# Reordering of the start-up phase on Scalar, Vector and GpSimd: mem norm halves, early epsilon constant, table preloads, and where rope, lambda and x-norm work sits among the weight splits

A Trainium2 kernel in raw Bass, reviewed for correctness before it was run.

## The reference

~~~python
import math
import jax
import jax.numpy as jnp
from jax import lax
import numpy as np
D_MODEL = 2048
BATCH = 1
SEQ = 256
DEPTH = 2
N_A_LAYERS = DEPTH // 2
N_B_LAYERS = DEPTH - N_A_LAYERS
Q_BLOCK = 128
ROPE_THETA = 10000.0
NORM_EPS = 1e-6
MLA_HEADS = 12
MLA_NOPE_DIM = 128
MLA_ROPE_DIM = 64
MLA_V_DIM = 128
Q_LORA_RANK = 512
KV_LORA_RANK = 512
DIFF_HEADS = 6
DIFF_HEAD_DIM = 128
DIFF_V_DIM = 2 * DIFF_HEAD_DIM
MEM_TOKENS = 256
MEM_HEADS = 4
MEM_HEAD_DIM = 128
D_FF = 5632
CONV_WIDTH = 3
A_IN_WIDTH = Q_LORA_RANK + KV_LORA_RANK + MLA_ROPE_DIM + MEM_HEADS * MEM_HEAD_DIM
B_IN_WIDTH = DIFF_HEADS * 2 * DIFF_HEAD_DIM + MEM_HEADS * MEM_HEAD_DIM
A_OUT_WIDTH = MLA_HEADS * MLA_V_DIM + MEM_HEADS * MEM_HEAD_DIM
B_OUT_WIDTH = DIFF_HEADS * DIFF_V_DIM + MEM_HEADS * MEM_HEAD_DIM
SHARED_KV_WIDTH = DIFF_HEADS * (2 * DIFF_HEAD_DIM + DIFF_V_DIM)
kernel_name = 'hybrid_mla_diffattn_yoco_convffn'
def rms_norm(x, gain):
    xf = x.astype(jnp.float32)
    xf = xf * lax.rsqrt(jnp.mean(xf * xf, axis=-1, keepdims=True) + NORM_EPS)
    return xf.astype(x.dtype) * gain
def rope(x, pos):
    dh = x.shape[-1]
    half = dh // 2
    inv_freq = jnp.exp(-math.log(ROPE_THETA) * jnp.arange(half, dtype=jnp.float32) * (2.0 / dh))
    ang = pos.astype(jnp.float32)[..., None] * inv_freq
    cos = jnp.cos(ang)[:, :, None, :]
    sin = jnp.sin(ang)[:, :, None, :]
    xf = x.astype(jnp.float32)
    x1, x2 = xf[..., :half], xf[..., half:]
    return jnp.concatenate([x1 * cos - x2 * sin, x2 * cos + x1 * sin], axis=-1).astype(x.dtype)
def _to_blocks(q):
    b, s = q.shape[:2]
    return jnp.moveaxis(q.reshape((b, s // Q_BLOCK, Q_BLOCK) + q.shape[2:]), 1, 0)
def _from_blocks(o):
    nb, b = o.shape[:2]
    return jnp.moveaxis(o, 0, 1).reshape((b, nb * Q_BLOCK) + o.shape[3:])
def _causal_mask(blk, s):
    q_pos = blk * Q_BLOCK + jnp.arange(Q_BLOCK)
    return jnp.arange(s)[None, :] <= q_pos[:, None]
def causal_attention(q, k, v, scale):
    s = k.shape[1]
    def one_block(args):
        blk, q_blk = args
        sc = jnp.einsum('bqhd,bkhd->bhqk', q_blk, k).astype(jnp.float32) * scale
        sc = jnp.where(_causal_mask(blk, s), sc, -jnp.inf)
        p = jax.nn.softmax(sc, axis=-1).astype(v.dtype)
        return jnp.einsum('bhqk,bkhd->bqhd', p, v)
    nb = s // Q_BLOCK
    return _from_blocks(lax.map(one_block, (jnp.arange(nb), _to_blocks(q))))
def differential_attention(q1, q2, k1, k2, v, lam, scale):
    s = k1.shape[1]
    def one_block(args):
        blk, q1_blk, q2_blk = args
        mask = _causal_mask(blk, s)
        s1 = jnp.einsum('bqhd,bkhd->bhqk', q1_blk, k1).astype(jnp.float32) * scale
        s2 = jnp.einsum('bqhd,bkhd->bhqk', q2_blk, k2).astype(jnp.float32) * scale
        p = (jax.nn.softmax(jnp.where(mask, s1, -jnp.inf), axis=-1)
             - lam * jax.nn.softmax(jnp.where(mask, s2, -jnp.inf), axis=-1))
        return jnp.einsum('bhqk,bkhd->bqhd', p.astype(v.dtype), v)
    nb = s // Q_BLOCK
    return _from_blocks(lax.map(one_block, (jnp.arange(nb), _to_blocks(q1), _to_blocks(q2))))
def memory_attention(q_mem, mem, mem_gain, w_mem_kv):
    b, s = q_mem.shape[:2]
    m = mem.shape[1]
    q = q_mem.reshape(b, s, MEM_HEADS, MEM_HEAD_DIM)
    kv = (rms_norm(mem, mem_gain) @ w_mem_kv).reshape(b, m, MEM_HEADS, 2 * MEM_HEAD_DIM)
    k, v = kv[..., :MEM_HEAD_DIM], kv[..., MEM_HEAD_DIM:]
    sc = jnp.einsum('bshd,bmhd->bhsm', q, k).astype(jnp.float32) * (MEM_HEAD_DIM ** -0.5)
    p = jax.nn.softmax(sc, axis=-1).astype(v.dtype)
    return jnp.einsum('bhsm,bmhd->bshd', p, v).reshape(b, s, MEM_HEADS * MEM_HEAD_DIM)
def mla_mixer(h, positions, mem, w_in, q_norm, w_uq, kv_norm, w_ukv, mem_norm, w_mem_kv, w_o):
    b, s = h.shape[:2]
    proj = h @ w_in
    i0 = Q_LORA_RANK
    i1 = i0 + KV_LORA_RANK
    i2 = i1 + MLA_ROPE_DIM
    q_lat, kv_lat, k_pe, q_mem = proj[..., :i0], proj[..., i0:i1], proj[..., i1:i2], proj[..., i2:]
    q = (rms_norm(q_lat, q_norm) @ w_uq).reshape(b, s, MLA_HEADS, MLA_NOPE_DIM + MLA_ROPE_DIM)
    q = jnp.concatenate([q[..., :MLA_NOPE_DIM], rope(q[..., MLA_NOPE_DIM:], positions)], axis=-1)
    kv = (rms_norm(kv_lat, kv_norm) @ w_ukv).reshape(b, s, MLA_HEADS, MLA_NOPE_DIM + MLA_V_DIM)
    k_pe = rope(k_pe[:, :, None, :], positions)
    k = jnp.concatenate([kv[..., :MLA_NOPE_DIM],
                         jnp.broadcast_to(k_pe, (b, s, MLA_HEADS, MLA_ROPE_DIM))], axis=-1)
    v = kv[..., MLA_NOPE_DIM:]
    o_main = causal_attention(q, k, v, (MLA_NOPE_DIM + MLA_ROPE_DIM) ** -0.5)
    o_main = o_main.reshape(b, s, MLA_HEADS * MLA_V_DIM)
    o_mem = memory_attention(q_mem, mem, mem_norm, w_mem_kv)
    return jnp.concatenate([o_main, o_mem], axis=-1) @ w_o
def shared_kv(x, positions, gain, w_kv):
    b, s = x.shape[:2]
    kv = (rms_norm(x, gain) @ w_kv).reshape(b, s, DIFF_HEADS, 2 * DIFF_HEAD_DIM + DIFF_V_DIM)
    k1 = rope(kv[..., :DIFF_HEAD_DIM], positions)
    k2 = rope(kv[..., DIFF_HEAD_DIM:2 * DIFF_HEAD_DIM], positions)
    v = kv[..., 2 * DIFF_HEAD_DIM:]
    return k1, k2, v
def diff_mixer(h, positions, mem, k1, k2, v, w_in, lq1, lk1, lq2, lk2, subln,
               mem_norm, w_mem_kv, w_o, lambda_init):
    b, s = h.shape[:2]
    proj = h @ w_in
    nq = DIFF_HEADS * 2 * DIFF_HEAD_DIM
    q = proj[..., :nq].reshape(b, s, DIFF_HEADS, 2 * DIFF_HEAD_DIM)
    q1 = rope(q[..., :DIFF_HEAD_DIM], positions)
    q2 = rope(q[..., DIFF_HEAD_DIM:], positions)
    lam = (jnp.exp(jnp.sum(lq1.astype(jnp.float32) * lk1.astype(jnp.float32)))
           - jnp.exp(jnp.sum(lq2.astype(jnp.float32) * lk2.astype(jnp.float32)))
           + lambda_init)
    o = differential_attention(q1, q2, k1, k2, v, lam, DIFF_HEAD_DIM ** -0.5)
    o = (rms_norm(o, subln) * (1.0 - lambda_init)).reshape(b, s, DIFF_HEADS * DIFF_V_DIM)
    o_mem = memory_attention(proj[..., nq:], mem, mem_norm, w_mem_kv)
    return jnp.concatenate([o, o_mem], axis=-1) @ w_o
def conv_ffn(h, w_in, conv_w, conv_b, w_out):
    s = h.shape[1]
    u = h @ w_in
    up = jnp.pad(u, ((0, 0), (CONV_WIDTH - 1, 0), (0, 0)))
    c = conv_b
    for j in range(CONV_WIDTH):
        c = c + conv_w[j] * up[:, j:j + s]
    g, val = c[..., :D_FF], c[..., D_FF:]
    return (jax.nn.gelu(g, approximate=True) * val) @ w_out
def setup_inputs(seed: int = 0) -> dict:
    key = jax.random.key(seed)
    keys = list(jax.random.split(key, 48))
    f32 = jnp.float32
    def nxt():
        return keys.pop()
    def dense(shape, fan_in):
        return jax.random.normal(nxt(), shape, f32) * (fan_in ** -0.5)
    def gain(shape):
        return 1.0 + 0.05 * jax.random.normal(nxt(), shape, f32)
    def small(shape, scale):
        return scale * jax.random.normal(nxt(), shape, f32)
    na, nb = N_A_LAYERS, N_B_LAYERS
    x = jax.random.normal(nxt(), (BATCH, SEQ, D_MODEL), f32)
    mem = jax.random.normal(nxt(), (BATCH, MEM_TOKENS, D_MODEL), f32)
    offsets = jax.random.randint(nxt(), (BATCH, 1), 0, 4096, dtype=jnp.int32)
    positions = (offsets + jnp.arange(SEQ, dtype=jnp.int32)[None, :]).astype(jnp.int32)
    return {
        'x': x,
        'mem': mem,
        'positions': positions,
        'a_attn_norm_pre': gain((na, D_MODEL)),
        'a_w_in': dense((na, D_MODEL, A_IN_WIDTH), D_MODEL),
        'a_q_norm': gain((na, Q_LORA_RANK)),
        'a_w_uq': dense((na, Q_LORA_RANK, MLA_HEADS * (MLA_NOPE_DIM + MLA_ROPE_DIM)), Q_LORA_RANK),
        'a_kv_norm': gain((na, KV_LORA_RANK)),
        'a_w_ukv': dense((na, KV_LORA_RANK, MLA_HEADS * (MLA_NOPE_DIM + MLA_V_DIM)), KV_LORA_RANK),
        'a_mem_norm': gain((na, D_MODEL)),
        'a_w_mem_kv': dense((na, D_MODEL, MEM_HEADS * 2 * MEM_HEAD_DIM), D_MODEL),
        'a_w_o': dense((na, A_OUT_WIDTH, D_MODEL), A_OUT_WIDTH),
        'a_attn_norm_post': gain((na, D_MODEL)),
        'shared_kv_norm': gain((D_MODEL,)),
        'shared_w_kv': dense((D_MODEL, SHARED_KV_WIDTH), D_MODEL),
        'b_attn_norm_pre': gain((nb, D_MODEL)),
        'b_w_in': dense((nb, D_MODEL, B_IN_WIDTH), D_MODEL),
        'b_lambda_q1': small((nb, DIFF_HEAD_DIM), 0.1),
        'b_lambda_k1': small((nb, DIFF_HEAD_DIM), 0.1),
        'b_lambda_q2': small((nb, DIFF_HEAD_DIM), 0.1),
        'b_lambda_k2': small((nb, DIFF_HEAD_DIM), 0.1),
        'b_subln': gain((nb, DIFF_V_DIM)),
        'b_mem_norm': gain((nb, D_MODEL)),
        'b_w_mem_kv': dense((nb, D_MODEL, MEM_HEADS * 2 * MEM_HEAD_DIM), D_MODEL),
        'b_w_o': dense((nb, B_OUT_WIDTH, D_MODEL), B_OUT_WIDTH),
        'b_attn_norm_post': gain((nb, D_MODEL)),
        'ffn_norm_pre': gain((DEPTH, D_MODEL)),
        'ffn_w_in': dense((DEPTH, D_MODEL, 2 * D_FF), D_MODEL),
        'ffn_conv_w': dense((DEPTH, CONV_WIDTH, 2 * D_FF), CONV_WIDTH),
        'ffn_conv_b': small((DEPTH, 2 * D_FF), 0.01),
        'ffn_w_out': dense((DEPTH, D_FF, D_MODEL), D_FF),
        'ffn_norm_post': gain((DEPTH, D_MODEL)),
    }
def reference(x, mem, positions,
              a_attn_norm_pre, a_w_in, a_q_norm, a_w_uq, a_kv_norm, a_w_ukv,
              a_mem_norm, a_w_mem_kv, a_w_o, a_attn_norm_post,
              shared_kv_norm, shared_w_kv,
              b_attn_norm_pre, b_w_in, b_lambda_q1, b_lambda_k1, b_lambda_q2, b_lambda_k2,
              b_subln, b_mem_norm, b_w_mem_kv, b_w_o, b_attn_norm_post,
              ffn_norm_pre, ffn_w_in, ffn_conv_w, ffn_conv_b, ffn_w_out, ffn_norm_post):
    k1 = k2 = v = None
    for layer in range(DEPTH):
        if layer < N_A_LAYERS:
            i = layer
            mix = mla_mixer(rms_norm(x, a_attn_norm_pre[i]), positions, mem,
                            a_w_in[i], a_q_norm[i], a_w_uq[i], a_kv_norm[i], a_w_ukv[i],
                            a_mem_norm[i], a_w_mem_kv[i], a_w_o[i])
            x = x + rms_norm(mix, a_attn_norm_post[i])
        else:
            j = layer - N_A_LAYERS
            if j == 0:
                k1, k2, v = shared_kv(x, positions, shared_kv_norm, shared_w_kv)
            lambda_init = 0.8 - 0.6 * math.exp(-0.3 * layer)
            mix = diff_mixer(rms_norm(x, b_attn_norm_pre[j]), positions, mem, k1, k2, v,
                             b_w_in[j], b_lambda_q1[j], b_lambda_k1[j], b_lambda_q2[j], b_lambda_k2[j],
                             b_subln[j], b_mem_norm[j], b_w_mem_kv[j], b_w_o[j], lambda_init)
            x = x + rms_norm(mix, b_attn_norm_post[j])
        f = conv_ffn(rms_norm(x, ffn_norm_pre[layer]), ffn_w_in[layer], ffn_conv_w[layer],
                     ffn_conv_b[layer], ffn_w_out[layer])
        x = x + rms_norm(f, ffn_norm_post[layer])
    return x
_drawn_inputs = setup_inputs
def setup_inputs(seed=0):
    import zlib
    import numpy as np
    out = dict(_drawn_inputs(seed))
    spreads = {}
    factors = {'b_attn_norm_pre': 3.885,
     'b_lambda_k2': 22.491,
     'b_mem_norm': 8.0,
     'ffn_conv_b': 4.755,
     'shared_kv_norm': 7.012,
     'b_lambda_q1': 7.459,
     'b_lambda_k1': 3.29,
     'b_subln': 23.281}
    for name, (base, spread) in spreads.items():
        noise = np.random.default_rng([zlib.crc32(name.encode()), seed]).standard_normal(out[name].shape)
        drawn = base * np.exp(spread * noise) if base else spread * noise
        out[name] = jnp.asarray(drawn.astype(out[name].dtype))
    for name, factor in factors.items():
        out[name] = (out[name] * factor).astype(out[name].dtype)
    return out
~~~

## The kernel before

This version passed the check below.

Parts that the change does not touch are left out, as marked.

~~~python
import math
from contextlib import ExitStack
import numpy as np
import concourse.bass as bass
from concourse import mybir
P = 128
F32 = mybir.dt.float32
F32R = mybir.dt.float32r
BF16 = mybir.dt.bfloat16
I32 = mybir.dt.int32
ALU = mybir.AluOpType
ACT = mybir.ActivationFunctionType
AX = mybir.AxisListType.X
S = 256
M = 256
TT = S // P
D = 2048
KC = D // P
AH, NOPE, RD = 12, 128, 64
LORA = 512
BH, HD, VD = 6, 128, 256
MH = 4
F = 5632
FC = F // P
EPS = 1e-6
LAMBDA_INIT = 0.8 - 0.6 * math.exp(-0.3)
THETA = 10000.0
SCALE_A = float(NOPE + RD) ** -0.5
SCALE_B = float(HD) ** -0.5
NEG = -3.0e38
R = 4
HOLD = R
AHEAD = 3
CUT = 7
DSTEPS = KC // 2
LSTEPS = LORA // P // 2
FSTEPS = FC // 2
FJ = F // 512
MEMA, MEMA_T = 0, 0
MEMB, MEMB_T = MEMA + 2 * DSTEPS, MEMA_T + 2
QLAT, QLAT_T = MEMB + 2 * DSTEPS, MEMB_T + 2
KVLAT, KVLAT_T = QLAT + DSTEPS, QLAT_T + 1
KVW = LORA + RD
QMEM, QMEM_T = KVLAT + KC, KVLAT_T + 1
UQ, UQ_T = QMEM + DSTEPS, QMEM_T + 1
UKV, UKV_T = UQ + 6 * LSTEPS, UQ_T + 6
OA, OA_T = UKV + 6 * LSTEPS, UKV_T + 6
IN0, IN0_T = OA + 4 * DSTEPS, OA_T + 4
OUT0, OUT0_T = IN0 + 2 * FJ * DSTEPS, IN0_T + 2 * FJ
SKV, SKV_T = OUT0 + 4 * FSTEPS, OUT0_T + 4
BQ, BQ_T = SKV + BH * DSTEPS, SKV_T + BH
OB, OB_T = BQ + 4 * DSTEPS, BQ_T + 4
IN1, IN1_T = OB + 4 * DSTEPS, OB_T + 4
OUT1, OUT1_T = IN1 + 2 * FJ * DSTEPS, IN1_T + 2 * FJ
STEPS, TILES = OUT1 + 4 * FSTEPS, OUT1_T + 4
GROUPS = [("C", 3), ("N", 8), ("N", 8), ("N", 2), ("N", 2), ("C", 1), ("C", 6), ("N", 8),
# ... lines 57 to 59 left out
GAIN_ROWS = {}
# ... lines 61 to 65 left out
N_GAIN = _row
MEM_CHUNK = KC - MH
N_SMALL, N_ROPE = 2, 2 + TT
ROUND = 1.5 * 2.0 ** 23
TWO_PI = (6.28125, float(np.float32(np.round((2 * math.pi - 6.28125) * 2 ** 20) / 2 ** 20)), None)
TWO_PI = TWO_PI[:2] + (2 * math.pi - TWO_PI[0] - TWO_PI[1],)
SIN_MAX = 3.1415925
SUB_BANKS = (4, 5, 2 - 2 * (OB_T % 2), 3 - 2 * (OB_T % 2), 6, 7)
# ... lines 74 to 77 left out
def program(nc, x_in, mem_in, positions, inv_freq, w, vec, out):
    with ExitStack() as ctx:
        sem = lambda name: ctx.enter_context(nc.semaphore(name))
# ... lines 81 to 83 left out
        KB = 1024
# ... lines 85 to 98 left out
        mTb_lo = at("mTb_lo", [P, KC, M], F32R, H0 + 48 * KB)
        mem = at("mem", [P, 2, D], F32, H0 + 64 * KB)
        gain_rows = at("gain_rows", [P, P], F32, H0 + 80 * KB)
        conv_rows = at("conv_rows", [2 * FC, 2, 4, P], F32, H0 + 81 * KB)
# ... lines 103 to 115 left out
        qmT_a = at("qmT_a", [P, MH, S], F32, H0 + 60 * KB)
        kmT_a = at("kmT_a", [P, MH, M], F32, H0 + 64 * KB)
        vm_a = at("vm_a", [P, 2, MH, P], F32, H0 + 68 * KB)
        qpT = at("qpT", [P, AH // 2, S], F32, H0 + 72 * KB)
        kpT = at("kpT", [P, S], F32, H0 + 78 * KB)
# ... lines 121 to 144 left out
        stat = at("stat", [P, 4, 8], F32, m + 4096)
        ssp = at("ssp", [P, 2, 8], F32, m + 4224)
        nrm = at("nrm", [P, 8], F32, m + 4288)
        osum = at("osum", [P, 3, 12], F32, m + 4320)
        neglam = at("neglam", [P, 4], F32, m + 4480)
        eps = at("eps", [P, 1], F32, m + 4512)
        pos_i = at("pos_i", [P, TT], I32, m + 4544)
        pos_f = at("pos_f", [P, TT], F32, m + 4576)
        assert m + 4608 + base <= 229344
        ps = ctx.enter_context(nc.psum_tensor("ps", [P, 8, 512], F32))
        w_landed = [sem(f"w_landed{k}") for k in range(R)]
        small_landed = sem("small_landed")
        rope_landed = sem("rope_landed")
        mem_landed = [sem(f"mem_landed{t}") for t in range(2)]
        x_landed = [sem(f"x_landed{t}") for t in range(TT)]
        gain_landed = sem("gain_landed")
        out_stored = sem("out_stored")
        hi_ready = sem("hi_ready")
        lo_ready = sem("lo_ready")
        step_used = sem("step_used")
        first_bank_done = sem("first_bank_done")
        bank_squared = sem("bank_squared")
        pair_act = sem("pair_act")
        pair_dve = sem("pair_dve")
        consts_ready = sem("consts_ready")
        pool_step = sem("pool_step")
        tr_ready = sem("tr_ready")
        tr_copied = sem("tr_copied")
        tr_hi = sem("tr_hi")
        tr_lo = sem("tr_lo")
        sq_ready = sem("sq_ready")
        sq_dve = sem("sq_dve")
        ss_ready = sem("ss_ready")
        std_ready = sem("std_ready")
        diag_ready = sem("diag_ready")
        x_piece = sem("x_piece")
        raw_ready = sem("raw_ready")
# ... lines 182 to 202 left out
        ITEMS_A = [("mla", h) for h in range(AH)] + [("mem", h) for h in range(MH)]
        ITEMS_B = [("diff", h) for h in range(BH)] + [("mem", h) for h in range(MH)]
# ... lines 205 to 207 left out
        def _(sp):
# ... lines 209 to 214 left out
            def tile(s0, name, steps, n0, per=0, i=None, width=512, first=0):
                cols = slice(n0, n0 + width) if i is None else bass.ds(n0, width)
                for k in range(steps):
                    c = (first + 2 * k) % (2 * steps)
                    load(s0 + k, view[name][:, c:c + 2, cols], per, i, 2 * width)
                    if s0 + k == MEMA + R - 1:
                        for t in range(TT):
                            sp.dma_start(x[:, t, :], x_in[t * P:(t + 1) * P, :])\
                                .then_inc(x_landed[t], 16)
            for t in range(2):
                sp.dma_start(mem[:, t, :], mem_in[t * P:(t + 1) * P, :]).then_inc(mem_landed[t], 16)
            for j in range(2):
                tile(MEMA + j * DSTEPS, "a_w_mem_kv", DSTEPS, 512 * j)
            for j in range(2):
                tile(MEMB + j * DSTEPS, "b_w_mem_kv", DSTEPS, 512 * j)
            tile(QLAT, "a_w_in", DSTEPS, 0)
            for c in range(KC):
# ... lines 232 to 255 left out
                with sp.Fori(0, 2) as i:
                    for j in range(2):
                        tile(s_out + j * FSTEPS, f"ffn_w_out{layer}", FSTEPS,
                             i * 1024 + 512 * j, 2 * FSTEPS, i)
            for q in range(4):
                sp.wait_ge(x_piece, 12 + q + 1)
                t, half = q // 2, q % 2
                sp.dma_start(out[t * P:(t + 1) * P, half * 1024:(half + 1) * 1024],
                             x[:, t, half * 1024:(half + 1) * 1024]).then_inc(out_stored, 16)
            sp.wait_ge(out_stored, 64)
        @blk.gpsimd
        def _(pool):
            nc.gpsimd.memset(ident[:, :], 0.0).then_inc(pool_step, 1)
            nc.gpsimd.memset(ident_b[:, :], 0.0).then_inc(pool_step, 1)
            nc.gpsimd.memset(mask_b[:, :], 0.0).then_inc(pool_step, 1)
            pool.wait_ge(pool_step, 3)
            for t in (ident, ident_b):
                nc.gpsimd.affine_select(out=t[:, :], in_=t[:, :], compare_op=ALU.not_equal,
                                        fill=1.0, base=0, pattern=[[-1, P]], channel_multiplier=1)\
                    .then_inc(consts_ready, 1)
            nc.gpsimd.affine_select(out=mask_b[:, :], in_=mask_b[:, :], compare_op=ALU.is_ge,
                                    fill=NEG, base=0, pattern=[[-1, P]], channel_multiplier=1)\
                .then_inc(consts_ready, 1)
            nc.gpsimd.memset(eps[:, :], EPS).then_inc(consts_ready, 1)
            pool.wait_ge(tr_copied, 3)
            pool.wait_ge(trig_ready, 1)
            pool.wait_ge(lam_prod, 1)
            pool.dma_start(gain_o[:, :], vec["a_post"].partition_broadcast(P))\
                .then_inc(gain_landed, 16)
            for k, (name, dst, step) in enumerate((("ffn_post0", gain_f, OUT0),
                                                   ("b_post", gain_o, OUT0),
                                                   ("ffn_post1", gain_f, OUT1))):
                if dst is gain_f:
                    pool.wait_ge(step_used, step)
                else:
                    pool.wait_ge(step_used, SKV)
                pool.dma_start(dst[:, :], vec[name].partition_broadcast(P)).then_inc(gain_landed, 16)
        @blk.tensor
        def _(pe):
# ... lines 295 to 298 left out
            def product(s0, steps, tile_no, xhi, xlo, parts, width=512, chunks=2, per=0, i=None,
# ... lines 300 to 305 left out
                for k, parts_now in turns:
# ... lines 307 to 312 left out
                    for c in range(chunks):
# ... lines 314 to 318 left out
                        for mode, bank, o0, on, tok, cols in parts_now:
                            dst = ps[:, bank if bank >= 4 else pair + bank, o0:o0 + on]
                            first = n_ch == 0 and bank not in seen
                            seen.add(bank)
                            last = n_ch == steps * chunks - 1
                            a_hi, a_lo = xhi[:, ch, tok], xlo[:, ch, tok]
# ... lines 325 to 336 left out
            whole = lambda n: (lambda a: a[:, 0:n])
            every = slice(0, S)
            tok_t = [slice(0, P), slice(P, S)]
            def n_parts(width=512):
                return [("N", t, 0, width, tok_t[t], whole(width)) for t in range(TT)]
# ... lines 342 to 402 left out
            def attend(items, km, vm, first_item):
# ... lines 404 to 441 left out
                def transposes(t):
# ... lines 443 to 447 left out
                    dst = ps[:, 4 + t % 2, :]
                    if kind == "mem":
                        moves = [(256 * q + P * k, 256 * k + P * q) for q in range(2) for k in range(2)]
                    else:
# ... lines 452 to 455 left out
                def outputs(t):
# ... lines 457 to 461 left out
                    dst = ps[:, 6 + t % 2, :]
                    if kind == "mem":
                        for k in range(2):
                            mm = nc.tensor.matmul(dst[:, 0:S], vm[:, k, h, :],
# ... lines 466 to 483 left out
                for t in range(lead):
                    scores(t)
                for t in range(n + 1):
                    if t + lead < n:
                        scores(t + lead)
                    if t < n:
                        transposes(t)
                    if t >= 1:
                        outputs(t - 1)
                items_done[0] += n
            pair_count = [0]
            pe.wait_ge(small_landed, 16 * N_SMALL)
            pe.wait_ge(consts_ready, 4)
            nc.tensor.transpose(ps[:, 4, 0:N_GAIN], gain_rows[0:N_GAIN, :],
                                ident[0:N_GAIN, 0:N_GAIN]).then_inc(tr_ready, 1)
            for layer in range(2):
                for k in range(4):
                    mm = nc.tensor.transpose(ps[:, 5 + layer, 88 * k:88 * (k + 1)],
                                             conv_rows[:, layer, k, :], ident[0:2 * FC, 0:2 * FC])
                mm.then_inc(tr_ready, 1)
            done["C"] = 3
            norm_product(mem, 1, MEMA, DSTEPS, MEMA_T, mTa_hi, mTa_lo, kv_parts())
            product(MEMA + DSTEPS, DSTEPS, MEMA_T + 1, mTa_hi, mTa_lo, kv_parts())
            product(MEMB, DSTEPS, MEMB_T, mTb_hi, mTb_lo, kv_parts())
            phase_free()
            pe.wait_ge(diag_ready, 2)
            base_n = done["N"]
            def x_group(g):
                if g >= 4:
                    pe.wait_ge(tr_lo, base_n + g - 3)
                norm_group(x, g)
            product(MEMB + DSTEPS, DSTEPS, MEMB_T + 1, mTb_hi, mTb_lo, kv_parts(), after=x_group)
            done["N"] += DSTEPS
            product(QLAT, DSTEPS, QLAT_T, xT_hi, xT_lo, n_parts(),
# ... lines 518 to 540 left out
            pair_count[0] = OA_T
            attend(ITEMS_A, kmT_a, vm_a, 0)
            def wide_product(s0, t0, steps, xhi, xlo, late=(), first_chunk=0):
                with pe.Fori(0, 2) as i:
# ... lines 545 to 608 left out
        def _(act):
# ... lines 610 to 632 left out
            def splits_to(s):
                for k in range(n_split[0], min(s, STEPS)):
                    split(k)
                n_split[0] = max(n_split[0], min(s, STEPS))
            def root(width, t0=0, t1=TT):
                count["std"] += 1
                act.wait_ge(ss_ready, count["std"])
                nc.scalar.activation(nrm[:, 2 + t0:2 + t1], nrm[:, t0:t1], ACT.Sqrt,
                                     bias=eps[:, :], scale=1.0 / width).then_inc(std_ready, 1)
            squared = scratch[:, :, :, :].rearrange("p a b c -> p (a b c)").bitcast(BF16)
            unused = lambda k, n: squared[:, 1024 * k:1024 * k + n]
            def squares(pieces):
                for k, (src, col) in enumerate(pieces):
                    a = nc.scalar.activation(unused(2 * k, src.free_size()), src, ACT.Square,
                                             accum_out=col)
                a.then_inc(sq_ready, 1)
                count["sq"] += 1
            def split_transposes(chunks, targets, following=None, start=3):
                for g in range(chunks // 2):
                    count["tr"] += 1
                    act.wait_ge(tr_ready, count["tr"])
                    for g0, hi in targets:
                        for c in range(2):
                            ch = 2 * g + c
                            a = nc.scalar.activation(hi[:, ch, :], ps[:, 4 + g % 4, 256 * c:256 * c + S],
                                                     ACT.Copy, scale=gcol[:, g0 + ch:g0 + ch + 1])
                    a.then_inc(tr_hi, 1)
                    if following is not None and g >= start:
                        splits_to(following + min(g + 1, CUT))
            def copy_transposed(dst, bank):
                count["tr"] += 1
                act.wait_ge(tr_ready, count["tr"])
                nc.scalar.activation(dst, ps[:, bank, 0:dst.free_size()], ACT.Copy)\
                    .then_inc(tr_copied, 1)
            act.wait_ge(consts_ready, 4)
            act.wait_ge(mem_landed[0], 16)
            squares([(mem[:, 0, :], ssp[:, 0, 0:1])])
            copy_transposed(gcol[:, 0:N_GAIN], 4)
            for layer in range(2):
                copy_transposed(conv[:, layer].rearrange("p j c -> p (j c)"), 5 + layer)
            root(D)
            splits_to(MEMA + AHEAD)
            split_transposes(KC, [(GAIN_ROWS["a_mem"], mTa_hi), (GAIN_ROWS["b_mem"], mTb_hi)], MEMA)
            def kv_epilogue(t, kT, heads, s_end):
                act.wait_ge(step_used, s_end)
                nc.scalar.activation(kT[:, heads, :].rearrange("p h s -> p (h s)"),
                                     ps[:, 2 * (t % 2), :], ACT.Copy).then_inc(pair_act, 1)
            splits_to(MEMA + DSTEPS + AHEAD)
            kv_epilogue(MEMA_T, kmT_a, slice(0, 2), MEMA + DSTEPS)
            act.wait_ge(range_ready, 1)
            nc.scalar.activation(cosine[:, :, :], rope_k[:, 0], ACT.Sin)
            nc.scalar.activation(sine[:, :, :], rope_k[:, 1], ACT.Sin).then_inc(trig_ready, 1)
            act.wait_ge(lam_prod, 1)
            nc.scalar.activation(neglam[:, 2:4], neglam[:, 0:2], ACT.Exp).then_inc(lam_exp, 1)
            for t in range(TT):
                act.wait_ge(x_landed[t], 16)
            squares([(x[:, t, :], ssp[:, t, 0:1]) for t in range(TT)])
            root(D)
            splits_to(MEMB + AHEAD)
            kv_epilogue(MEMA_T + 1, kmT_a, slice(2, 4), MEMB)
            splits_to(MEMB + DSTEPS + AHEAD)
            kv_epilogue(MEMB_T, kmT_b, slice(0, 2), MEMB + DSTEPS)
            split_transposes(KC, [(GAIN_ROWS["a_pre"], xT_hi)], MEMB + DSTEPS + AHEAD, 0)
            splits_to(QLAT + AHEAD)
            kv_epilogue(MEMB_T + 1, kmT_b, slice(2, 4), QLAT)
            def latent_epilogue(k, t, s_end):
                act.wait_ge(step_used, s_end)
                pr = 2 * (t % 2)
                nc.scalar.activation(lat[:, k, 0, :], ps[:, pr, :], ACT.Copy).then_inc(pair_act, 1)
                act.wait_ge(pair_act, t + 1)
                act.wait_ge(pair_dve, t + 1)
                squares([(lat[:, k, u, :], ssp[:, u, 0:1]) for u in range(TT)])
                root(LORA)
            def to_scratch(dst, src):
                return nc.scalar.activation(dst, src, ACT.Copy).then_inc(raw_ready, 1)
# ... lines 708 to 736 left out
            for j in range(6):
                splits_to(UKV + (j + 1) * LSTEPS + AHEAD)
                if j == 0:
                    copy_transposed(qpT[:, 5, :], 5)
                kv_epilogue(UKV_T + j, kT_a, slice(2 * j, 2 * j + 2), UKV + (j + 1) * LSTEPS)
            def attend(items, first_item, scale):
                t0 = first_item
                is_b = first_item > 0
                def exps(t):
                    kind, h = items[t]
                    act.wait_ge(max_ready, t0 + t + 1)
                    if t >= 2:
                        act.wait_ge(pT_ready, t0 + t - 1)
                    sc = scale if kind != "mem" else SCALE_B
                    for j in range(2 if kind == "diff" else 1):
                        b = 2 * (t % 2) + j if is_b else t % 4
                        cuts = ((0, 256), (256, 512)) if kind == "mem" else ((0, P), (P, 3 * P))
                        for q, (a, z) in enumerate(cuts):
                            e = nc.scalar.activation(
                                probs[:, t % 2, j, a:z], ps[:, b, a:z], ACT.Exp, scale=sc,
                                bias=stat[:, t % 4, 2 * j + q:2 * j + q + 1],
                                accum_out=sums[:, t % 4, 2 * j + q:2 * j + q + 1])
                    e.then_inc(e_ready, 1)
                def copy_pT(t):
                    kind, h = items[t]
                    act.wait_ge(pT_ready, t0 + t + 1)
                    if t >= 2:
                        act.wait_ge(o_ready, t0 + t - 1)
                    n = 512 if kind == "mem" else 3 * P
                    nc.scalar.activation(pT[:, t % 2, 0:n], ps[:, 4 + t % 2, 0:n], ACT.Copy)\
                        .then_inc(pT_copied, 1)
                def output(t):
# ... lines 769 to 771 left out
                    if kind == "diff":
                        for q in range(TT):
                            a = nc.scalar.activation(
                                unused(2 * (t % 2) + q, VD), src[:, VD * q:VD * (q + 1)], ACT.Square,
                                accum_out=osum[:, 0, 2 * h + q:2 * h + q + 1])
                        a.then_inc(o_hi, 1)
                    else:
                        ch = h if kind == "mla" else 12 + h
                        nc.scalar.activation(xT_hi[:, ch, :], src[:, 0:S], ACT.Copy).then_inc(o_hi, 1)
                for t in range(len(items) + 2):
                    if t < len(items):
                        exps(t)
                    if 1 <= t <= len(items):
                        copy_pT(t - 1)
                    if t >= 2:
                        output(t - 2)
                    if is_b and t == len(items) - 1:
                        act.wait_ge(o_hi, t0 + BH)
                        nc.scalar.activation(osum[:, 1, :], osum[:, 0, :], ACT.Sqrt, bias=eps[:, :],
                                             scale=1.0 / VD).then_inc(ostd_ready, 1)
            sums = stat[:, :, 4:8]
            attend(ITEMS_A, 0, SCALE_A)
            pieces = [0]
            def wide_epilogue(s0, t0, steps, last=False):
                end = s0 + 4 * steps
                for j in range(3):
                    splits_to(s0 + (j + 1) * steps + AHEAD)
                    act.wait_ge(step_used, s0 + (j + 1) * steps)
                    for u in range(TT):
                        a = nc.scalar.activation(
                            unused(2 * (j % 2) + u, 512), ps[:, 2 * ((t0 + j) % 2) + u, :],
                            ACT.Square, accum_out=ssp[:, u, j:j + 1])
                    a.then_inc(pair_act, 1)
                splits_to(end)
                def last_tile(t):
                    return nc.scalar.activation(unused(t, 512), ps[:, 2 * ((t0 + 3) % 2) + t, :],
                                                ACT.Square, accum_out=ssp[:, t, 3:4])
                def updated(t):
                    for half in range(2):
                        pieces[0] += 1
                        act.wait_ge(x_piece, pieces[0])
                        a = nc.scalar.activation(unused(2 + half, 1024),
                                                 x[:, t, half * 1024:(half + 1) * 1024],
                                                 ACT.Square, accum_out=ssp[:, t, half:half + 1])
                    a.then_inc(sq_ready, 1)
                count["held"] += 2
                act.wait_ge(first_bank_done, count["held"])
                last_tile(0).then_inc(bank_squared, 1)
                root(D, 0, 1)
                if not last:
                    splits_to(end + 1)
# ... lines 823 to 825 left out
                if not last:
                    root(D, 0, 1)
                root(D, 1, 2)
                if not last:
                    splits_to(end + 2)
                    updated(1)
                    root(D, 1, 2)
                    splits_to(end + AHEAD)
            def ffn_epilogues(layer, s_in, t_in, g_count):
                splits_to(s_in + CUT)
                def first_tap(i, j):
                    act.wait_ge(step_used, val(s_in + (j + 1) * DSTEPS, 2 * DSTEPS, i))
                    for m4 in range(4):
                        ch = i * 4 + (m4 + j * FC)
                        a = nc.scalar.activation(
                            scratch[:, j, m4, :],
                            ps[:, 2 * ((t_in + j) % 2) + m4 // 2, 256 * (m4 % 2):256 * (m4 % 2) + S],
                            ACT.Identity, scale=conv[:, layer, 2, bass.ds(ch, 1)],
                            bias=conv[:, layer, 3, bass.ds(ch, 1)])
                    a.then_inc(pair_act, 1)
# ... lines 846 to 879 left out
                    copy_transposed(kT_b[:, 10:12, :].rearrange("p h s -> p (h s)"), 5)
                else:
                    for q in range(2):
                        h0 = 4 * (j - 1) + 2 * q
                        copy_transposed(qT_b[:, h0:h0 + 2, :].rearrange("p h s -> p (h s)"), 6 + q)
                raw_epilogue(BQ_T + j, 512, BQ + (j + 1) * DSTEPS)
            splits_to(OB + AHEAD)
            act.wait_ge(step_used, OB)
            nc.scalar.activation(qmT_b[:, 0:2, :].rearrange("p h s -> p (h s)"),
                                 ps[:, 2 * ((BQ_T + 3) % 2), :], ACT.Copy).then_inc(pair_act, 1)
            for q in range(2):
                copy_transposed(qT_b[:, 8 + 2 * q:10 + 2 * q, :].rearrange("p h s -> p (h s)"), 6 + q)
            attend(ITEMS_B, len(ITEMS_A), SCALE_B)
            for h in range(BH):
                count["tr"] += 1
                act.wait_ge(tr_ready, count["tr"])
                for c in range(2):
                    g0 = GAIN_ROWS["subln"] + c
                    a = nc.scalar.activation(xT_hi[:, 2 * h + c, :],
                                             ps[:, SUB_BANKS[h], 256 * c:256 * c + S], ACT.Copy, scale=gcol[:, g0:g0 + 1])
                a.then_inc(tr_hi, 1)
            wide_epilogue(OB, OB_T, DSTEPS)
            split_transposes(KC, [(GAIN_ROWS["ffn_pre"] + KC, xT_hi)], IN1)
            ffn_epilogues(1, IN1, IN1_T, FJ)
            wide_epilogue(OUT1, OUT1_T, FSTEPS, last=True)
        @blk.vector
        def _(dve):
# ... lines 907 to 927 left out
            def sums(parts, t0=0, t1=TT):
                nc.vector.reduce_sum(nrm[:, t0:t1], ssp[:, t0:t1, 0:parts], axis=AX)\
                    .then_inc(ss_ready, 1)
            def inverse_std(t0=0, t1=TT):
                count["std"] += 1
                dve.wait_ge(std_ready, count["std"])
                link(nc.vector.reciprocal(nrm[:, 4 + t0:4 + t1], nrm[:, 2 + t0:2 + t1]))
            def diagonal(dst, tiles=range(TT)):
                for t in tiles:
                    d = nc.vector.tensor_scalar(dst[:, t, :], ident[:, :], nrm[:, 4 + t:5 + t], None,
                                                ALU.mult)
                d.then_inc(diag_ready, 1)
            def norm(parts, dst=diag):
                count["sq"] += 1
                dve.wait_ge(sq_ready, count["sq"])
                sums(parts)
                inverse_std()
                diagonal(dst)
            def split_transposes(chunks, targets, following=None, start=3):
                for g in range(chunks // 2):
                    count["N"] += 1
                    dve.wait_ge(tr_hi, count["N"])
                    for g0, hi, lo in targets:
                        for c in range(2):
                            ch = 2 * g + c
                            d = nc.vector.scalar_tensor_tensor(
                                out=lo[:, ch, :], in0=ps[:, 4 + g % 4, 256 * c:256 * c + S],
                                scalar=gcol[:, g0 + ch:g0 + ch + 1], in1=hi[:, ch, :].bitcast(F32),
                                op0=ALU.mult, op1=ALU.subtract)
                    d.then_inc(tr_lo, 1)
                    if following is not None and g >= start:
                        splits_to(following + min(g + 1, CUT))
            def angles_and_lambda():
                dve.wait_ge(rope_landed, 16 * N_ROPE)
                link(nc.vector.tensor_copy(pos_f[:, :], pos_i[:, :]))
                for t in range(TT):
                    d = nc.vector.tensor_scalar(angle[:, t, :], freq[:, :], pos_f[:, t:t + 1], None,
                                                ALU.mult)
                link(d)
                for k, quarter in ((0, 0.25), (1, 0.0)):
                    d = nc.vector.tensor_scalar(turns[:, k], angle[:, :, :], 1.0 / (2 * math.pi), quarter,
                                                ALU.mult, ALU.add)
                link(d)
                link(nc.vector.tensor_scalar(turns[:, :], turns[:, :], ROUND, ROUND, ALU.add,
                                             ALU.subtract))
                for k in range(2):
                    d = nc.vector.scalar_tensor_tensor(
                        out=rope_k[:, k], in0=turns[:, k], scalar=-TWO_PI[0], in1=angle[:, :, :],
                        op0=ALU.mult, op1=ALU.add)
                link(d)
                for part in TWO_PI[1:]:
                    link(nc.vector.scalar_tensor_tensor(
                        out=rope_k[:, :], in0=turns[:, :], scalar=-part, in1=rope_k[:, :],
                        op0=ALU.mult, op1=ALU.add))
                link(nc.vector.tensor_scalar_add(rope_k[:, 0], rope_k[:, 0], math.pi / 2))
                nc.vector.tensor_scalar(rope_k[:, :], rope_k[:, :], SIN_MAX, -SIN_MAX, ALU.min, ALU.max)\
                    .then_inc(range_ready, 1)
                lr = lam_rows[:, :, :].rearrange("p (a b) n -> p a b n", a=2)
                link(nc.vector.tensor_tensor(lr[:, :, 0, :], lr[:, :, 0, :], lr[:, :, 1, :], ALU.mult))
                nc.vector.reduce_sum(neglam[:, 0:2], lr[:, :, 0, :], axis=AX).then_inc(lam_prod, 1)
            squared = scratch[:, 1].rearrange("p a b -> p (a b)").bitcast(BF16)
            dve.wait_ge(mem_landed[1], 16)
            nc.vector.tensor_tensor_reduce(
                out=squared, in0=mem[:, 1, :], in1=mem[:, 1, :], scale=1.0, scalar=0.0,
                op0=ALU.mult, op1=ALU.add, accum_out=ssp[:, 1, 0:1]).then_inc(sq_dve, 1)
            dve.wait_ge(sq_dve, 1)
            norm(1)
            splits_to(MEMA + AHEAD)
            dve.wait_ge(tr_copied, 3)
            g0 = GAIN_ROWS["subln"]
            link(nc.vector.tensor_scalar(gcol[:, g0:g0 + 2], gcol[:, g0:g0 + 2], 1.0 - LAMBDA_INIT,
                                         None, ALU.mult))
            split_transposes(KC, [(GAIN_ROWS["a_mem"], mTa_hi, mTa_lo),
                                  (GAIN_ROWS["b_mem"], mTb_hi, mTb_lo)], MEMA)
            def v_epilogue(t, v, heads, s_end):
                dve.wait_ge(step_used, s_end)
                nc.vector.tensor_copy(v[:, :, heads, :].rearrange("p t h n -> p t (h n)"),
                                      ps[:, 2 * (t % 2) + 1, :].rearrange("p (t n) -> p t n", t=2))\
                    .then_inc(pair_dve, 1)
            splits_to(MEMA + DSTEPS + AHEAD)
            angles_and_lambda()
            v_epilogue(MEMA_T, vm_a, slice(0, 2), MEMA + DSTEPS)
            dve.wait_ge(lam_exp, 1)
            link(nc.vector.tensor_tensor(neglam[:, 0:1], neglam[:, 3:4], neglam[:, 2:3], ALU.subtract))
            link(nc.vector.tensor_scalar_add(neglam[:, 0:1], neglam[:, 0:1], -LAMBDA_INIT))
            norm(1)
            splits_to(MEMB + AHEAD)
            v_epilogue(MEMA_T + 1, vm_a, slice(2, 4), MEMB)
            splits_to(MEMB + DSTEPS + AHEAD)
            v_epilogue(MEMB_T, vm_b, slice(0, 2), MEMB + DSTEPS)
            split_transposes(KC, [(GAIN_ROWS["a_pre"], xT_hi, xT_lo)], MEMB + DSTEPS + AHEAD, 0)
            splits_to(QLAT + AHEAD)
            v_epilogue(MEMB_T + 1, vm_b, slice(2, 4), QLAT)
            raw = scratch[:, 0].rearrange("p a b -> p (a b)")
            tmp = scratch[:, 1].rearrange("p a b -> p (a b)")
            def rotate(semaphore, value, row, width, c0, half, twice=False):
                dve.wait_ge(semaphore, value)
                v4 = lambda a: a[:, 0:TT * row].rearrange("p (t n) -> p t n", t=TT)[:, :, 0:width]\
                    .rearrange("p t (g d) -> p t g d", d=2 * half)
                xr, tr = v4(raw), v4(tmp)
# ... lines 1028 to 1030 left out
                sin = sine[:, :, c0:c0 + half].unsqueeze(2).to_broadcast(wide)
                a, b = (slice(0, half), slice(half, 2 * half))
                d = nc.vector.tensor_tensor(tr[:, :, :, a], xr[:, :, :, b], sin, ALU.mult)
                if not twice:
                    d.then_inc(pair_dve, 1)
                nc.vector.tensor_tensor(tr[:, :, :, b], xr[:, :, :, a], sin, ALU.mult)
                nc.vector.tensor_tensor(xr[:, :, :, a], xr[:, :, :, a], cos, ALU.mult)
                link(nc.vector.tensor_tensor(xr[:, :, :, b], xr[:, :, :, b], cos, ALU.mult))
                nc.vector.tensor_tensor(xr[:, :, :, a], xr[:, :, :, a], tr[:, :, :, a], ALU.subtract)
                d = nc.vector.tensor_tensor(xr[:, :, :, b], xr[:, :, :, b], tr[:, :, :, b], ALU.add)
                if twice:
                    link(d)
# ... lines 1043 to 1045 left out
            def latent_epilogue(k, t, s_end, dst):
                dve.wait_ge(step_used, s_end)
                nc.vector.tensor_copy(lat[:, k, 1, :], ps[:, 2 * (t % 2) + 1, :]).then_inc(pair_dve, 1)
                norm(1, dst)
            splits_to(KVLAT + AHEAD)
            latent_epilogue(0, QLAT_T, KVLAT, diag)
# ... lines 1052 to 1063 left out
            for j in range(6):
                splits_to(UKV + (j + 1) * LSTEPS + AHEAD)
                v_epilogue(UKV_T + j, v_a, slice(2 * j, 2 * j + 2), UKV + (j + 1) * LSTEPS)
            def attend(items, first_item, scale):
                t0 = first_item
                is_b = first_item > 0
                def maxima(t):
                    kind, h = items[t]
                    dve.wait_ge(s_ready, t0 + t + 1)
                    m4 = stat[:, t % 4, :]
                    if kind == "mem":
                        b = 2 * (t % 2) if is_b else t % 4
                        n = 2
# ... lines 1077 to 1085 left out
                    link(d)
                    sc = SCALE_B if kind == "mem" else scale
                    nc.vector.tensor_scalar(m4[:, 0:n], m4[:, 0:n], -sc, None, ALU.mult)\
                        .then_inc(max_ready, 1)
                def normalise(t):
# ... lines 1091 to 1095 left out
                    p = probs[:, t % 2]
                    cuts = ((0, 256), (256, 512)) if kind == "mem" else ((0, P), (P, 3 * P))
                    if kind == "diff":
                        nc.vector.tensor_scalar(m4[:, 6:8], m4[:, 6:8], neglam[:, 0:1], None, ALU.mult)
# ... lines 1100 to 1138 left out
            def wide_epilogue(s0, t0, steps, y, gain, last=False):
# ... lines 1140 to 1156 left out
                def update(t):
                    inverse_std(t, t + 1)
                    for half in range(2):
                        cols = slice(half * 1024, (half + 1) * 1024)
                        nc.vector.scalar_tensor_tensor(
                            out=x[:, t, cols], in0=y[:, t, cols], scalar=nrm[:, 4 + t:5 + t],
                            in1=x[:, t, cols], op0=ALU.mult, op1=ALU.add).then_inc(x_piece, 1)
                def sum_updated(t):
                    count["sq"] += 1
                    dve.wait_ge(sq_ready, count["sq"])
                    sums(2, t, t + 1)
                def next_diagonal(t):
# ... lines 1169 to 1265 left out
_INS = ["x", "mem", "positions", "a_attn_norm_pre", "a_w_in", "a_q_norm", "a_w_uq", "a_kv_norm",
# ... lines 1267 to 1270 left out
_GAINS = ["a_attn_norm_pre", "a_mem_norm", "b_mem_norm", "b_attn_norm_pre", "shared_kv_norm",
          "ffn_norm_pre", "a_q_norm", "a_kv_norm", "b_subln"]
_LAMBDAS = ["b_lambda_q1", "b_lambda_k1", "b_lambda_q2", "b_lambda_k2"]
_PACKED = _GAINS + _LAMBDAS + ["ffn_conv_w", "ffn_conv_b"]
# ... lines 1275 to 1287 left out
def kernel(**inputs):
# ... lines 1289 to 1292 left out
    def give(name, v):
        arrays[f"in_{name}"] = np.ascontiguousarray(v)
        aps[name] = nc.dram_tensor(f"in_{name}", v.shape, mybir.dt.from_np(v.dtype),
# ... lines 1296 to 1309 left out
    f = nc.dram_tensor("in_freq", freq.shape, F32, kind="ExternalInput").ap()
    out = nc.dram_tensor("out_0", (1, S, D), F32, kind="ExternalOutput").ap()
# ... lines 1312 to 1315 left out
~~~

## The change

The change shortens the start of the kernel and hides activation-table switches. Both row tiles of `mem` are now squared half by ScalarE and half by VectorE, so neither engine squares a whole tile. `eps` is set first under its own semaphore, so a dummy Sqrt can pull its table in while the loads are still in flight. Rope angles, lambda and the x norm are moved between weight splits, so that TensorE keeps receiving operands, and further dummy activations load the Exp or Sqrt table ahead of the attention and epilogue phases.

~~~diff
--- before.py
+++ after.py
@@ -165,8 +165,9 @@
         first_bank_done = sem("first_bank_done")
         bank_squared = sem("bank_squared")
         pair_act = sem("pair_act")
         pair_dve = sem("pair_dve")
+        eps_ready = sem("eps_ready")
         consts_ready = sem("consts_ready")
         pool_step = sem("pool_step")
         tr_ready = sem("tr_ready")
         tr_copied = sem("tr_copied")
@@ -264,8 +265,9 @@
                              x[:, t, half * 1024:(half + 1) * 1024]).then_inc(out_stored, 16)
             sp.wait_ge(out_stored, 64)
         @blk.gpsimd
         def _(pool):
+            nc.gpsimd.memset(eps[:, :], EPS).then_inc(eps_ready, 1)
             nc.gpsimd.memset(ident[:, :], 0.0).then_inc(pool_step, 1)
             nc.gpsimd.memset(ident_b[:, :], 0.0).then_inc(pool_step, 1)
             nc.gpsimd.memset(mask_b[:, :], 0.0).then_inc(pool_step, 1)
             pool.wait_ge(pool_step, 3)
@@ -275,9 +277,8 @@
                     .then_inc(consts_ready, 1)
             nc.gpsimd.affine_select(out=mask_b[:, :], in_=mask_b[:, :], compare_op=ALU.is_ge,
                                     fill=NEG, base=0, pattern=[[-1, P]], channel_multiplier=1)\
                 .then_inc(consts_ready, 1)
-            nc.gpsimd.memset(eps[:, :], EPS).then_inc(consts_ready, 1)
             pool.wait_ge(tr_copied, 3)
             pool.wait_ge(trig_ready, 1)
             pool.wait_ge(lam_prod, 1)
             pool.dma_start(gain_o[:, :], vec["a_post"].partition_broadcast(P))\
@@ -492,9 +493,9 @@
                         outputs(t - 1)
                 items_done[0] += n
             pair_count = [0]
             pe.wait_ge(small_landed, 16 * N_SMALL)
-            pe.wait_ge(consts_ready, 4)
+            pe.wait_ge(consts_ready, 3)
             nc.tensor.transpose(ps[:, 4, 0:N_GAIN], gain_rows[0:N_GAIN, :],
                                 ident[0:N_GAIN, 0:N_GAIN]).then_inc(tr_ready, 1)
             for layer in range(2):
                 for k in range(4):
@@ -663,34 +664,43 @@
                 count["tr"] += 1
                 act.wait_ge(tr_ready, count["tr"])
                 nc.scalar.activation(dst, ps[:, bank, 0:dst.free_size()], ACT.Copy)\
                     .then_inc(tr_copied, 1)
-            act.wait_ge(consts_ready, 4)
-            act.wait_ge(mem_landed[0], 16)
-            squares([(mem[:, 0, :], ssp[:, 0, 0:1])])
+            def load_table(func):
+                nc.scalar.activation(nrm[:, 6:7], eps[:, :], func)
+            act.wait_ge(eps_ready, 1)
+            load_table(ACT.Sqrt)
+            for t in range(2):
+                act.wait_ge(mem_landed[t], 16)
+                a = nc.scalar.activation(unused(t, 1024), mem[:, t, 0:1024], ACT.Square,
+                                         accum_out=ssp[:, t, 0:1])
+            a.then_inc(sq_ready, 1)
+            root(D)
             copy_transposed(gcol[:, 0:N_GAIN], 4)
             for layer in range(2):
                 copy_transposed(conv[:, layer].rearrange("p j c -> p (j c)"), 5 + layer)
-            root(D)
             splits_to(MEMA + AHEAD)
             split_transposes(KC, [(GAIN_ROWS["a_mem"], mTa_hi), (GAIN_ROWS["b_mem"], mTb_hi)], MEMA)
             def kv_epilogue(t, kT, heads, s_end):
                 act.wait_ge(step_used, s_end)
                 nc.scalar.activation(kT[:, heads, :].rearrange("p h s -> p (h s)"),
                                      ps[:, 2 * (t % 2), :], ACT.Copy).then_inc(pair_act, 1)
             splits_to(MEMA + DSTEPS + AHEAD)
             kv_epilogue(MEMA_T, kmT_a, slice(0, 2), MEMA + DSTEPS)
+            splits_to(MEMA + DSTEPS + AHEAD + 2)
             act.wait_ge(range_ready, 1)
             nc.scalar.activation(cosine[:, :, :], rope_k[:, 0], ACT.Sin)
             nc.scalar.activation(sine[:, :, :], rope_k[:, 1], ACT.Sin).then_inc(trig_ready, 1)
+            splits_to(MEMA + DSTEPS + AHEAD + 4)
             act.wait_ge(lam_prod, 1)
             nc.scalar.activation(neglam[:, 2:4], neglam[:, 0:2], ACT.Exp).then_inc(lam_exp, 1)
+            splits_to(MEMB + AHEAD)
+            kv_epilogue(MEMA_T + 1, kmT_a, slice(2, 4), MEMB)
             for t in range(TT):
                 act.wait_ge(x_landed[t], 16)
             squares([(x[:, t, :], ssp[:, t, 0:1]) for t in range(TT)])
+            splits_to(MEMB + AHEAD + 3)
             root(D)
-            splits_to(MEMB + AHEAD)
-            kv_epilogue(MEMA_T + 1, kmT_a, slice(2, 4), MEMB)
             splits_to(MEMB + DSTEPS + AHEAD)
             kv_epilogue(MEMB_T, kmT_b, slice(0, 2), MEMB + DSTEPS)
             split_transposes(KC, [(GAIN_ROWS["a_pre"], xT_hi)], MEMB + DSTEPS + AHEAD, 0)
             splits_to(QLAT + AHEAD)
@@ -789,12 +799,14 @@
                         act.wait_ge(o_hi, t0 + BH)
                         nc.scalar.activation(osum[:, 1, :], osum[:, 0, :], ACT.Sqrt, bias=eps[:, :],
                                              scale=1.0 / VD).then_inc(ostd_ready, 1)
             sums = stat[:, :, 4:8]
+            load_table(ACT.Exp)
             attend(ITEMS_A, 0, SCALE_A)
             pieces = [0]
             def wide_epilogue(s0, t0, steps, last=False):
                 end = s0 + 4 * steps
+                load_table(ACT.Sqrt)
                 for j in range(3):
                     splits_to(s0 + (j + 1) * steps + AHEAD)
                     act.wait_ge(step_used, s0 + (j + 1) * steps)
                     for u in range(TT):
@@ -888,8 +900,9 @@
             nc.scalar.activation(qmT_b[:, 0:2, :].rearrange("p h s -> p (h s)"),
                                  ps[:, 2 * ((BQ_T + 3) % 2), :], ACT.Copy).then_inc(pair_act, 1)
             for q in range(2):
                 copy_transposed(qT_b[:, 8 + 2 * q:10 + 2 * q, :].rearrange("p h s -> p (h s)"), 6 + q)
+            load_table(ACT.Exp)
             attend(ITEMS_B, len(ITEMS_A), SCALE_B)
             for h in range(BH):
                 count["tr"] += 1
                 act.wait_ge(tr_ready, count["tr"])
@@ -985,14 +998,17 @@
                 lr = lam_rows[:, :, :].rearrange("p (a b) n -> p a b n", a=2)
                 link(nc.vector.tensor_tensor(lr[:, :, 0, :], lr[:, :, 0, :], lr[:, :, 1, :], ALU.mult))
                 nc.vector.reduce_sum(neglam[:, 0:2], lr[:, :, 0, :], axis=AX).then_inc(lam_prod, 1)
             squared = scratch[:, 1].rearrange("p a b -> p (a b)").bitcast(BF16)
-            dve.wait_ge(mem_landed[1], 16)
-            nc.vector.tensor_tensor_reduce(
-                out=squared, in0=mem[:, 1, :], in1=mem[:, 1, :], scale=1.0, scalar=0.0,
-                op0=ALU.mult, op1=ALU.add, accum_out=ssp[:, 1, 0:1]).then_inc(sq_dve, 1)
-            dve.wait_ge(sq_dve, 1)
-            norm(1)
+            for t in range(2):
+                dve.wait_ge(mem_landed[t], 16)
+                nc.vector.tensor_tensor_reduce(
+                    out=squared[:, 1024 * t:1024 * (t + 1)], in0=mem[:, t, 1024:2048],
+                    in1=mem[:, t, 1024:2048], scale=1.0, scalar=0.0, op0=ALU.mult, op1=ALU.add,
+                    accum_out=ssp[:, t, 1:2]).then_inc(sq_dve, 1)
+            dve.wait_ge(sq_dve, 2)
+            dve.wait_ge(consts_ready, 3)
+            norm(2)
             splits_to(MEMA + AHEAD)
             dve.wait_ge(tr_copied, 3)
             g0 = GAIN_ROWS["subln"]
             link(nc.vector.tensor_scalar(gcol[:, g0:g0 + 2], gcol[:, g0:g0 + 2], 1.0 - LAMBDA_INIT,
@@ -1004,16 +1020,17 @@
                 nc.vector.tensor_copy(v[:, :, heads, :].rearrange("p t h n -> p t (h n)"),
                                       ps[:, 2 * (t % 2) + 1, :].rearrange("p (t n) -> p t n", t=2))\
                     .then_inc(pair_dve, 1)
             splits_to(MEMA + DSTEPS + AHEAD)
+            v_epilogue(MEMA_T, vm_a, slice(0, 2), MEMA + DSTEPS)
             angles_and_lambda()
-            v_epilogue(MEMA_T, vm_a, slice(0, 2), MEMA + DSTEPS)
+            splits_to(MEMB + AHEAD)
             dve.wait_ge(lam_exp, 1)
             link(nc.vector.tensor_tensor(neglam[:, 0:1], neglam[:, 3:4], neglam[:, 2:3], ALU.subtract))
             link(nc.vector.tensor_scalar_add(neglam[:, 0:1], neglam[:, 0:1], -LAMBDA_INIT))
+            v_epilogue(MEMA_T + 1, vm_a, slice(2, 4), MEMB)
+            splits_to(MEMB + AHEAD + 2)
             norm(1)
-            splits_to(MEMB + AHEAD)
-            v_epilogue(MEMA_T + 1, vm_a, slice(2, 4), MEMB)
             splits_to(MEMB + DSTEPS + AHEAD)
             v_epilogue(MEMB_T, vm_b, slice(0, 2), MEMB + DSTEPS)
             split_transposes(KC, [(GAIN_ROWS["a_pre"], xT_hi, xT_lo)], MEMB + DSTEPS + AHEAD, 0)
             splits_to(QLAT + AHEAD)
~~~

## The check

The check is the build for the chip, then a run in the instruction-level simulator with its race detector on. The run must end, and the outputs must be finite and agree with the reference within bounds. The ways it can end:

A. it passes
B. a data race: two accesses to the same memory (SBUF, PSUM or DRAM) that nothing orders, a PSUM bank conflict among them
C. a semaphore race: a wait that different increments can meet, or an increment or clear that is not ordered with a wait and can change what the wait sees
D. deadlock or hang: instructions wait on each other for ever, whether the build finds the cycle, the simulator stops, or the run times out
E. NaN or inf turns up in an output or on the way
F. wrong values: finite, but they differ from the reference by more than the check allows
G. a read of memory that was never written or still holds another tile's data, or an access out of bounds
H. the build refuses the kernel: no space, an operand or instruction that the hardware rules do not allow, or a check of the builder such as low-precision accumulation
I. the chip stops the program with an error

## The review, before the run

**Deadlock in the reordered splits (highest risk).** The constants give MEMA=0, DSTEPS=8, MEMB=16, R=HOLD=4, AHEAD=3. The split bodies are not shown. With four slots, split k should need `step_used >= k-3`, and each low half needs the matching high half.
- VectorE has split k<11 before `v_epilogue(MEMA_T, ...)` and `angles_and_lambda()`, so TensorE can reach `step_used` 11.
- ScalarE's `splits_to(MEMA + DSTEPS + AHEAD + 2)` ends at k=12 and needs 9. The `+ 4` call ends at k=14 and needs exactly 11. Both can be met without further VectorE work.
- The angle code shows no wait on ScalarE, so `range_ready` and `lam_prod` always arrive.
- VectorE's `splits_to(MEMB + AHEAD)` needs high halves up to k=18. ScalarE makes them after Exp, which needs only `lam_prod`. VectorE waits for `lam_exp` after its splits. There is no cycle.
- For the x norm, VectorE splits k<21 before `norm(1)`, and ScalarE splits k<22 before `root(D)`. Since 21 ≤ 22, VectorE never needs a high half held behind the root. ScalarE's k=21 needs `step_used` 18, and the low halves allow 21.
- `squares` on x precedes those splits, so `sq_ready` 2 arrives.
- In the prologue, ScalarE's root waits for `ss_ready`. VectorE reaches that after `sq_dve` 2, `consts_ready` 3 and `sq_ready` 1. TensorE's first transposes need neither `tr_copied` nor the norm, so moving root before the copies closes no loop.

**Semaphore counts.** `consts_ready` now gets three increments, all from GpSimd, and the visible waits are for 3. `eps_ready` gets one. `sq_dve` gets two and is waited for at 2; no other use is visible. `std_ready`, `ss_ready`, `pair_act`, `pair_dve` and `tr_ready` keep their order. The open-coded mem squares skip ScalarE's `count["sq"]`, but no visible ScalarE wait uses it, and `updated` already skipped it.

**Lost transitive ordering.** VectorE used to learn of `ident` through ScalarE's old wait. The added `dve.wait_ge(consts_ready, 3)` comes before `diagonal`. TensorE has its own wait. ScalarE needs only `eps`, covered by `act.wait_ge(eps_ready, 1)`.

**Scratch and statistics.** ScalarE writes bf16 0:2048 of `scratch` through `unused(t, 1024)`; VectorE writes `scratch[:, 1]`, the other half. `ssp` columns 0 and 1 are disjoint, and all four sums exist before `sums(2)`. The Trainium skill's VectorE page says a same-engine read after write needs a semaphore; the wait for `sq_dve` 2 supplies it. The later full-scratch `squares` on x follows `ss_ready`, so it is ordered after VectorE's writes.

**Aliases.** `kmT_a` and `vm_a` (H0+64 to 72 KB) lie over `mem`. Both first epilogues still wait for `step_used` 8, after the mem transposes. `v_epilogue` now precedes the angle code, which would hurt only if the angle buffers shared `vm_a`. The DMA into `gain_o` waits for `tr_copied`, `trig_ready` and `lam_prod`, which suggests `lam_rows` and `freq` sit beyond `conv_rows`. The second write of `diag` follows `step_used` 16, so TensorE's mem reads are done.

**`load_table`.** It writes `nrm[:, 6:7]`. Visible uses of `nrm` stop at column 5, and 8 columns fit the 32 bytes before `osum`. Sqrt and Exp of 1e-6 are finite, and nothing visible reads the result. Repeated writes come from one engine that passes waits between them, as with `unused`.

**PSUM.** Tile 1 is still read from bank 2 by ScalarE and bank 3 by VectorE, and TensorE's tile 2 needs only the tile 0 evacuation. `gcol` is still written before `tr_ready` for the first norm group, if TensorE waits for the bank 4 copy as before.

**Numerics.** Only the summation of the mem squares is regrouped.

**Least trust:** the split schedule around `splits_to(MEMB + AHEAD + 2)` and `+ 3`, and hidden uses of `sq_dve` or `nrm` column 6.

A 86%, B 5%, C 2%, D 3%, E 0.5%, F 1.5%, G 0.5%, H 1%, I 0.5%
Forecast: A.

## The result

The version passed the check.

## Which parts matter

Each of these was run through the same check:

- the change without its part at lines 989 to 1015 (from `dve.wait_ge(mem_landed[1], 16)`) of the kernel before: failed with a data race ("RaceCondition: Single-core race (core 0) / WRITE(ssp_108) without proper synchronization with prior op WRITE(ssp_108) which is DVE instruction #1, but this WRITE is only synchronized with DVE instructions through #0. / Prior Instruction I-11653 : DVE TENSOR_TENSOR_REDUCE wait:S[mem_landed1]>=16 out=[dt.bfloat16@scratch_98_set+2048:[[4096, 128], [1, 2048]], dt.float32@ssp_108_set+8:[[16, 128], [1, 1]]] in=[dt.float32@mem_63_set+2048:[[4096, 128], [1, 2048]], dt.float32@mem_63_set+2048:[[4096, 128], [1, 2048]], 0, 1] isa_opcode=174 verify=True op_name=TENS")

## Why

The run that decides most left out VectorE's part (the block from `dve.wait_ge(mem_landed[1], 16)` and the reordering down to the second `v_epilogue`). It failed with a data race on `ssp`. The tool names the earlier write as a DVE TENSOR_TENSOR_REDUCE to `ssp_108_set+8`. A row of `ssp` holds 2 × 8 values, so offset 8 is `ssp[:, 1, 0]`.

In the changed ScalarE code, `accum_out=ssp[:, t, 0:1]` at t = 1 writes that same element. ScalarE has no wait on VectorE by then, so nothing orders the two. The message as printed does not name the second writer, but this is the one the code shows. The full version avoids this race because VectorE now writes `accum_out=ssp[:, t, 1:2]`. The four partial sums have four elements, so they need no mutual order. `dve.wait_ge(sq_dve, 2)` and the `sq_ready` wait inside `norm(2)` put all four before the sum.

The squares themselves also go to separate bytes. The tool shows VectorE's `scratch` output at bf16 offset 2048 of a 4096 row. ScalarE's `unused(t, 1024)` covers 0:2048. The helper `squares` would not have done this: it uses `unused(2 * k, ...)`, so the second half-tile would land at 2048:3072, inside VectorE's half. The open-coded loop avoids that (not run).

`norm(2)` must go with the split. `norm(1)` would sum column 0 only, which is half of each row's squares, and give wrong values (not run). The left-out run could not show this, because the race stopped it first. ScalarE next writes `ssp` for x after `root(D)`, whose `ss_ready` wait follows VectorE's read.

The constants rest on counts. GpSimd now raises `consts_ready` three times, once per `affine_select`, and the waits ask for 3; a wait left at 4 could never be met (not run). ScalarE no longer waits for these constants, so its `sq_ready` no longer tells VectorE that `ident` exists. `dve.wait_ge(consts_ready, 3)` before `norm(2)` restores the order for `diagonal`. Without it VectorE's reads of `ident` would be unordered with GpSimd's writes (not run). `eps` has its own count, `act.wait_ge(eps_ready, 1)`.

The prologue has no cycle. ScalarE's `root(D)` comes before its copies and waits for the sum inside VectorE's `norm(2)`. VectorE's wait for `tr_copied` comes after `norm(2)`, and GpSimd's comes after it has built the constants.

Lambda is similar. ScalarE splits k < 13, waits for `range_ready`, splits k < 15, waits for `lam_prod`, and then raises `lam_exp`. VectorE runs `angles_and_lambda()` before `splits_to(MEMB + AHEAD)` and waits for `lam_exp` afterwards. If those VectorE splits stood before the angle code, they would need ScalarE's high half 13 while ScalarE waited at `range_ready`, if a low half waits for its high half as the semaphore names suggest (not run).

The full pass covers the hidden split bodies and aliased buffers in this schedule. No run isolates the table preloads, the `eps` move or the moved splits. The left-out run removed VectorE's reordering too and stopped at its first fault, so it says nothing about whether ScalarE's new order would work with VectorE's old one.

## On a chip

The pass does not show that the dummy activations save time on a chip. The Trainium skill's page on ScalarE's activation LUTs says a switch to a different table set costs about 2.7 µs and that the back end places the loads, so the gain depends on where those loads land. It also gives `sqrt` a loose error budget.

## The review in hindsight

The forecast was right. The deciding step was "`ssp` columns 0 and 1 are disjoint, and all four sums exist before `sums(2)`": the left-out run raced on exactly the element that the old VectorE code would share with the new ScalarE code. The offsets in the tool message also confirm its split of `scratch` into two halves.

The note on lost transitive ordering was sound. It saw that dropping ScalarE's constants wait removed VectorE's knowledge of `ident`, and it found the added wait that replaces it.

Its split-schedule arithmetic rested on a guessed body for `split`, which it said openly; the pass agrees with the outcome but does not test the individual bounds. It named that schedule as least trusted, while the only fault seen in a run came from the accumulator columns. No real flaw follows from that, since the review had closed that place with the right lines.

## What to carry to other kernels

When work on one statistic is divided between two engines, change both engines together. Check that each partial result has its own element, that the discarded elementwise outputs do not overlap, and that the final sum takes in every part; here one side alone gave a write-write race on the shared accumulator. The Trainium skill's VectorE page adds that a same-engine read after write also needs a semaphore, so count the engine's own partial sums in the wait.
